# A change to a kernel

A Trainium2 kernel in raw Bass. Each change is traced through the code before it is run; then its result is given, and at the end why.

## The inputs

From the reference program:

~~~python
D_MODEL = 1024
BATCH = 1
SEQ = 1024
DEPTH = 2
GRID_W = 64
CTX_LEN = 256
MLA_HEADS = 8
MLA_NOPE = 64
MLA_ROPE = 32
MLA_V = 64
MLA_QK = MLA_NOPE + MLA_ROPE
MLA_WIDTH = MLA_HEADS * MLA_V
Q_RANK = 256
KV_RANK = 128
SC_WIDTH = 256
SC_K = 3
CF_WIDTH = 256
CF_K = 31
D_MIX = MLA_WIDTH + SC_WIDTH + CF_WIDTH
IN_SPLITS = (Q_RANK, KV_RANK, MLA_ROPE, MLA_WIDTH, SC_WIDTH, SC_WIDTH, SC_WIDTH, SC_WIDTH, 2 * CF_WIDTH, CF_WIDTH)
D_IN = Q_RANK + KV_RANK + MLA_ROPE + MLA_WIDTH + 4 * SC_WIDTH + 3 * CF_WIDTH
ROPE_THETA = 10000.0
Q_BLOCK = 128
EPS = 1e-6
LN_EPS = 1e-5
DEPTH_2 = 1
N_MOD = 6
ADA_SCALE = 0.5
DN_ALPHA = (2 * DEPTH_2) ** 0.25
DN_BETA = (8 * DEPTH_2) ** -0.25
SSD_HEADS = 8
SSD_HEAD_DIM = 64
SSD_INNER = SSD_HEADS * SSD_HEAD_DIM
SSD_GROUPS = 2
SSD_STATE = 128
SSD_CONV = 3
SSD_CHUNK = 128
SSD_XBC = SSD_INNER + 2 * SSD_GROUPS * SSD_STATE
RWKV_HEADS = 4
RWKV_HEAD_DIM = 64
RWKV_WIDTH = RWKV_HEADS * RWKV_HEAD_DIM
RWKV_DECAY_LORA = 64
GLA_HEADS = 4
def setup_inputs(seed=0):
    out = dict(first_inputs(seed))
    for name, value in second_inputs(seed + 1).items():
        if name != "x":
            out[name + "_2"] = value
    return out
def setup_inputs(seed=0):
    import zlib
    import numpy as np
    out = dict(_drawn_inputs(seed))
    spreads = {}
    factors = {'ctx': 3.96,
     'q_norm_w': 8.0,
     'kv_norm_w': 6.849,
     'q_head_norm_w': 8.0,
     'k_head_norm_w': 8.0,
     'cf_conv_b': 5.34,
     'cf_ln_w': 6.617,
     'cf_ln_b': 7.927,
     'cf_pw_b': 4.92,
     'ctx_2': 5.488,
     'c_ctx_2': 6.443,
     'ssd_conv_b_2': 23.3,
     'ssd_dt_bias_2': 81.76,
     'ssd_a_log_2': 2.678,
     'ssd_d_2': 38.528,
     'ssd_norm_w_2': 13.641,
     'rwkv_w2_2': 8.0,
     'rwkv_a0_2': 8.0,
     'rwkv_a2_2': 4.832,
     'rwkv_kk_2': 25.874,
     'rwkv_ka_2': 4.675,
     'rwkv_rk_2': 4.234,
     'rwkv_lnx_w_2': 36.89,
     'rwkv_lnx_b_2': 200.0,
     'gla_gu_2': 5.805,
     'gla_gb_2': 4.408,
     'gla_norm_w_2': 29.616,
     'ln2_b_2': 2.804}
    for name, (base, spread) in spreads.items():
        noise = np.random.default_rng([zlib.crc32(name.encode()), seed]).standard_normal(out[name].shape)
        drawn = base * np.exp(spread * noise) if base else spread * noise
        out[name] = jnp.asarray(drawn.astype(out[name].dtype))
    for name, factor in factors.items():
        out[name] = (out[name] * factor).astype(out[name].dtype)
    return out
~~~

## The kernel

This version passes the check below. Parts that the changes do not touch are left out, as marked.

~~~python
from contextlib import ExitStack, nullcontext
import numpy as np
import concourse.bass as bass
from concourse import mybir
F32 = mybir.dt.float32
U32 = mybir.dt.uint32
I32 = mybir.dt.int32
ALU = mybir.AluOpType
ACT = mybir.ActivationFunctionType
AX = mybir.AxisListType
P = 128
NCTX = 256
NX = 1024
T = NCTX + NX
NT = T // P
D = 1024
KT = D // P
# ... lines 18 to 25 left out
GRIDW = 64
RCH = 64
GCH = 32
XR, HR, ST, WB, WORK, VEC = 0, 10240, 20480, 24576, 24576, 49200
# ... lines 30 to 35 left out
    parts, at, n = [], {}, 0
# ... lines 37 to 42 left out
        at[name] = (n, a.shape[1])
# ... lines 44 to 66 left out
    for name, C, scale in (("r", RCH, -np.exp(-0.5)), ("g", GCH, 1.0)):
# ... lines 68 to 99 left out
    at, n = {}, 0
    for name, a, l in COLUMNS:
        at[name] = n
# ... lines 103 to 113 left out
    def __init__(self, sem, known, dry):
        self.sem, self.n, self.known, self.dry = sem, 0, known, dry
    def of(self, *scope):
        return Points(self, scope)
class Points:
    def __init__(self, count, scope):
        self.count, self.scope, self.mine = count, scope, 0
    def hit(self, *name):
        c = self.count
        c.n += 1
        self.mine = c.n
        if name:
            c.known[self.scope + name] = c.n
        return c.sem
    def note(self, *name):
        self.count.known[self.scope + name] = self.mine
    def has(self, *name):
        return self.scope + name in self.count.known
    def at(self, *name):
        c = self.count
        return c.sem, (1 if c.dry else c.known[self.scope + name])
    def own(self):
        return self.count.sem, self.mine or max(self.count.n, 1)
class Landing:
    def __init__(self, sems, known, dry):
        self.sems, self.n, self.known, self.dry, self.told = sems, 0, known, dry, 0
# ... lines 140 to 143 left out
    def hit(self, *name):
        i, r = self.n % len(self.sems), self.n // len(self.sems)
        self.n += 1
        self.known[name] = (i, 16 * (r + 1))
        return self.sems[i]
    def at(self, *name):
        i, v = (0, 16) if self.dry else self.known[name]
        return self.sems[i], v
# ... lines 152 to 174 left out
def staged(*lanes):
    lanes, t = sorted(lanes, key=lambda x: x[0]), 0
    while lanes:
        for lane in list(lanes):
            if lane[0] <= t and next(lane[1], "end") == "end":
                lanes.remove(lane)
        t += 1
def steps(g):
    for _ in g:
        pass
def paced(g, counts):
    for n in counts:
        for _ in range(n):
# ... lines 188 to 190 left out
def build(nc, A, out):
    with ExitStack() as ctx:
        sem = lambda name: ctx.enter_context(nc.semaphore(name))
        ar = ctx.enter_context(nc.sbuf_tensor("arena", [P, ARENA], F32))
# ... lines 195 to 209 left out
def program(nc, A, B, out, ar, ps, sems, known, pe, dve, act, pool, sp):
    dry = nc is None
    count = lambda name: Count(sems[name], known.setdefault(name, {}), dry)
    TC, VC, SC, GC = (count(f"{n}_done") for n in ("tensor", "vector", "scalar", "gpsimd"))
    landing = lambda name: Landing(sems[name], known.setdefault(name, {}), dry)
    ld, st = landing("loaded"), landing("stored")
    points = lambda *s: (TC.of(*s), VC.of(*s), SC.of(*s), GC.of(*s))
# ... lines 217 to 230 left out
    def bank(b, n=512, p=P):
        return ps[0:p, 512 * b:512 * b + n]
    _, cat = host_constants()
# ... lines 234 to 238 left out
    ident, ones = cm("id"), cm("ones")
    V0 = CONST - A["columns"]
    cols = {name: V0 + o for name, o in A["column_at"].items()}
    def col(name, j=0, n=1):
        return reg(cols[name] + j, n)
# ... lines 244 to 247 left out
    X = reg(XR, 10240).rearrange("p (k t) -> p k t", k=KT)
    H = reg(HR, 10240).rearrange("p (k t) -> p k t", k=KT)
    class modulation:
        def __init__(self, S, wdram, bias, cn, ccn, n, wbuf, nbuf, dst, columns):
            self.a = (S, wdram, bias, cn, ccn, n, wbuf, nbuf, dst)
            self.nblk, self.nj = n // 512, n // P
            self.cs = reg(ACOL - 16, 16).rearrange("p (k c) -> p k c", c=2)
            self.row = reg(wbuf + 4096 * nbuf, 512)
            self.m = dst
            self.columns = columns
            self.groups = [(r, min(4, self.nblk - r)) for r in range(0, self.nblk, 4)]
# ... lines 259 to 276 left out
        def scalar(self, e):
            S, cn, ccn = self.a[0], self.a[3], self.a[4]
            Tn, Vn, Sn, Gn = points(S)
            e.activation(self.cs[:, :, 0], col(cn, 0, 8), ACT.Silu).then_inc(Sn.hit(), 1)
            e.activation(self.cs[:, :, 1], col(ccn, 0, 8), ACT.Silu).then_inc(Sn.hit("silu"), 1)
            for r, nb in self.groups:
                for _ in range(KT // 2 + 1):
                    yield
            yield
# ... lines 286 to 337 left out
        def __init__(self, S, src, blocks):
            self.S, self.src, self.blocks = S, src, blocks
# ... lines 340 to 346 left out
        def __init__(self, sq, rs, mean, banks, opened=None, per_lane=0):
            self.sq, self.rs, self.mean, self.banks, self.opened = sq, rs, mean, banks, opened
            self.lanes, self.drawn, self.per_lane = [], [], per_lane
# ... lines 350 to 361 left out
        def __init__(self, S, src, dst, centre, eps, acol, scol, block, room, there, columns=lambda e: None, quick=False):
            self.S, self.src, self.dst, self.centre, self.eps, self.acol, self.scol = S, src, dst, centre, eps, acol, scol
            self.t0, self.n = block
            self.room, self.there, self.columns = room, there, columns
            self.q = len(room.lanes)
            self.before = room.lanes[-1] if room.lanes else None
            room.lanes.append(self)
            self.sq = [room.buffer(self, k) for k in range(KT)]
            self.base = dst if centre else src
            self.bank, self.quick = room.banks[self.q % 2], quick
# ... lines 372 to 427 left out
            e.tensor_scalar(rs, self.bank[:, 0:n], 1.0 / D, self.eps, ALU.mult, ALU.add).then_inc(Vn.hit("var"), 1)
# ... lines 429 to 434 left out
                e.tensor_tensor(self.part(self.dst, k), self.part(self.base, k), rs, ALU.mult).then_inc(Vn.hit("scaled", k), 1)
# ... lines 436 to 492 left out
            self.stores = [n for n, t in enumerate(self.tiles) if t[1]["kind"] not in ("pad", "four")]
            self.place = {n: q for q, n in enumerate(self.stores)}
    def job(kind, name, w, n0, n1, func=None, **more):
        return dict(kind=kind, name=name, w=w, n0=n0, n1=n1, func=func, **more)
# ... lines 497 to 499 left out
        def __init__(self, S, plan, src, norms, after, fine=None):
            self.S, self.plan, self.src, self.after = S, plan, src, after
            self.norms = {lane.t0: lane for lane in norms}
            self.stage = [reg(ST + 512 * i, 512) for i in range(8)]
            self.fine = len(plan.tiles) if fine is None else fine
            assert fine is None or fine % 4 == 0
        def bank(self, n):
            return bank(n % 4 if n < self.fine else n % 2)
# ... lines 508 to 522 left out
        def staged(self, n):
            p, f = self.shape(n)
            return self.stage[self.plan.place[n] % 8][0:p, 0:f]
# ... lines 526 to 627 left out
    def row_bcast(e, dst, src1, *name):
        ld.turn(e)
        e.dma_start(dst, src1.partition_broadcast(P)).then_inc(ld.hit(*name), 16)
# ... lines 631 to 875 left out
            e.tensor_tensor(qt_, qt_, hs.unsqueeze(2).broadcast_to([P, HN, QK]), ALU.mult).then_inc(Vn.hit("scaled", n), 1)
# ... lines 877 to 898 left out
    class first_into:
# ... lines 900 to 945 left out
        def convolutions(self, e):
            l, last, cbuf = self.l, self.last, self.cbuf
            Vn = VC.of(self.S)
            ready = lambda name: SC.of(self.S).at("out", self.plan.ends[name])
# ... lines 950 to 1013 left out
    class out_project:
        def __init__(self, S, wdram, blocks, m, ready):
            self.S, self.wdram, self.m, self.ready = S, wdram, m, ready
            self.tiles = [(b, k) for b in blocks for k in range(KT)]
# ... lines 1018 to 1026 left out
        def tensor(self, e):
            Tn, Vn, Sn, Gn = points(self.S)
            for n, (b, k) in enumerate(self.tiles):
                t0, nn = b
                if k == 0:
                    self.ready(e, b)
                if n < KT and k % 4 == 0:
                    e.wait_ge(*ld.at(self.S, "w", k // 4))
                if n >= 4:
                    e.wait_ge(*Vn.at("added", self.tiles[n - 4][0][0], self.tiles[n - 4][1]))
                w = self.half(k // 4)[:, :, P * (k % 4):P * (k % 4) + P]
                for q in range(KT):
                    i = e.matmul(bank(n % 4)[:, 0:nn], w[:, q, :], H[:, q, t0:t0 + nn], start=q == 0, stop=q == KT - 1)
                i.then_inc(Tn.hit("mm", t0, k), 1)
                Tn.note("half", k // 4)
                yield
        def vector(self, e, x_ready=None):
            Tn, Vn, Sn, Gn = points(self.S)
            for n, (b, k) in enumerate(self.tiles):
                (t0, nn), c_ = b, int(b[0] < NCTX)
                if x_ready:
                    x_ready(e, b, k)
                e.wait_ge(*Tn.at("mm", t0, k))
                e.scalar_tensor_tensor(X[:, k, t0:t0 + nn], bank(n % 4)[:, 0:nn], self.m[:, 16 + k, c_:c_ + 1], X[:, k, t0:t0 + nn],
                                       ALU.mult, ALU.add).then_inc(Vn.hit("added", t0, k), 1)
                yield
    class conv_end:
        def __init__(self, l, last, cbuf, plan):
            self.l, self.cbuf, self.plan, self.S, self.IN = l, cbuf, plan, f"conv{l}", f"layer{l}in"
            self.lo, self.hi = (XO, XO + NX) if last else (CO, XO + NX)
            self.c_gate, self.b_gate, self.z = ([cbuf[nm, 0], cbuf[nm, 1]] for nm in ("ca", "sc", "cg"))
            self.mean, self.rs = cbuf["tmp"][:, 0:512], cbuf["tmp"][:, 512:1024]
            self.sq = [cbuf["sb", 0][:, 0:512], cbuf["sb", 0][:, 512:1024]]
            self.pw = reg(CB + 11 * PW, 512).rearrange("p (k n) -> p k n", k=2)
            self.blocks = TB3[1:] if last else TB3
            self.segs = [(b[0] + (CO if b[0] < NCTX else XO - NCTX), b[1]) for b in self.blocks]
# ... lines 1063 to 1065 left out
        def vector(self, e):
# ... lines 1067 to 1073 left out
                e.tensor_tensor(y[:, lo:hi], y[:, lo:hi], b_[:, lo:hi], ALU.mult).then_inc(Vn.hit("gated"), 1)
            for si, (t0, n) in enumerate(self.segs):
                mean, rs = self.mean[:, 0:n], self.rs[:, 0:n]
# ... lines 1077 to 1085 left out
                e.tensor_scalar(rs, bank(7)[:, 0:n], 1.0 / 256, 1e-5, ALU.mult, ALU.add).then_inc(Vn.hit("var", si), 1)
# ... lines 1087 to 1090 left out
                    e.tensor_tensor(z[ft][:, t0:t0 + n], z[ft][:, t0:t0 + n], rs, ALU.mult).then_inc(Vn.hit("scaled", si, ft), 1)
# ... lines 1092 to 1135 left out
        def scalar(self, e):
# ... lines 1137 to 1139 left out
            for si, (t0, n) in enumerate(self.segs):
                rs = self.rs[:, 0:n]
# ... lines 1142 to 1167 left out
    def attention(l, last):
        S = f"att{l}"
        Tn, Vn, Sn, Gn = points(S)
# ... lines 1171 to 1187 left out
        items = [(ti, hp + i) for ti, hp in pairs for i in range(2)]
        N = len(items)
# ... lines 1190 to 1193 left out
        def before(n, q, step=1):
            return next((i for i in range(n - step, -1, -step) if q < len(parts(i))), None)
        def halves(m):
            nk = keys(2 * m)
# ... lines 1198 to 1226 left out
        def core_tensor(e):
# ... lines 1228 to 1244 left out
            def products(m, half):
                b, nk = value(m), keys(2 * m)
# ... lines 1247 to 1303 left out
                    e.tensor_tensor(H[:, 0:4, tok], H[:, 0:4, tok], gab[r % 2], ALU.mult).then_inc(Vn.hit("gated", r), 1)
# ... lines 1305 to 1337 left out
        final = parts(N - 1)[-1][0]
        class ended:
# ... lines 1340 to 1343 left out
            def all(self, e):
                e.wait_ge(*Tn.at("value", N // 2 - 1))
                e.wait_ge(*Vn.at("gated", len(seq) - 1))
                e.wait_ge(*Sn.at("turn", N - 1, final))
# ... lines 1348 to 1354 left out
    order = [list(range(NT)), [1, 0] + list(range(NT - 1, 1, -1))]
    h8 = lambda a: a.rearrange("p (h n) -> p h n", h=8)
    h4 = lambda a: a.rearrange("p (h n) -> p h n", h=4)
    v8 = lambda a: a.rearrange("p (g n) -> p g n", g=8)
    class Bump:
        def __init__(self, o):
            self.o = o
# ... lines 1362 to 1366 left out
    class Slots:
        def __init__(self, banks):
            self.banks, self.uses = banks, []
# ... lines 1370 to 1373 left out
        def of(self, *use):
            return self.banks[self.uses.index(use) % len(self.banks)]
        def free(self, e, Vn, Sn, *use):
            q = self.uses.index(use) - len(self.banks)
            if q >= 0 and self.uses[q] is None:
                q -= len(self.banks)
            if q >= 0:
# ... lines 1381 to 1387 stand in the diff
        bt = al(2560).rearrange("p (j n) -> p j n", j=NT)
        Y = al(4096).rearrange("p (j n) -> p j n", j=8)
# ... lines 1390 to 1392 left out
        dtb, alg, dsk = al(16), al(16), al(8)
        xer, yo = [al(512), al(512)], al(512)
# ... lines 1395 to 1401 stand in the diff
        assert al.o <= CB
        al = Bump(before)
        gd, gu, gb_, gtmp = al(1280), al(128), [al(128), al(128)], al(2560)
        al = Bump(CB)
# ... lines 1406 to 1415 stand in the diff
        inflows = [n for n, (step, d) in enumerate(items) if step < NT - 1]
# ... lines 1417 to 1422 stand in the diff
            return xp[i][:, o:o + P]
        def hb(a, d, ti, full=True):
            o = (160 * d if full else 0) + 16 * ti + 8 * d
            return a[:, o:o + 8].unsqueeze(2).broadcast_to([P, 8, 64])
        def load_sync(e):
# ... lines 1428 to 1430 left out
            for d in range(2):
                load(gd[32 * d:32 * d + 16, :], B["gd_d"][16 * d:16 * d + 16, :], gla, "gd", d)
                load(gu[32 * d:32 * d + 16, :], A["gla_gu_2"][0, d], gla, "gu", d)
                row_bcast(e, gb_[d], A["gla_gb_2"][0, d], gla, "gb", d)
            load(v3(dtt), B["dt_d"].rearrange("(j p) n -> p j n", p=P), ssd, "dt")
            row_bcast(e, dtb, A["ssd_dt_bias_2"][0].rearrange("a b -> (a b)"), ssd, "dtb")
            row_bcast(e, alg, A["ssd_a_log_2"][0].rearrange("a b -> (a b)"), ssd, "alg")
# ... lines 1438 to 1446 stand in the diff
            for d in range(2):
                e.wait_ge(*ld.at(gla, "gd", d))
                e.wait_ge(*ld.at(gla, "gu", d))
# ... lines 1450 to 1454 left out
            for ti in range(NT):
                if ti >= 2:
                    e.wait_ge(*Sn.at("xs", ti - 2))
                for k in range(4):
                    op = e.transpose(bank(ti % 2)[:, P * k:P * k + P], fm(k, ti), ident)
                op.then_inc(Tn.hit("xs", ti), 1)
# ... lines 1461 to 1466 left out
            e.wait_ge(*Sn.at("xs", NT - 1))
# ... lines 1468 to 1472 left out
            e.wait_ge(*Vn.at("gla"))
# ... lines 1474 to 1482 left out
        def prepare_vector(e):
# ... lines 1484 to 1518 left out
            e.tensor_scalar(gla_, gla_, 1.0 / 16.0, None, ALU.mult).then_inc(Vn.hit("gla"), 1)
            e.wait_ge(*Tn.at("xs", NT - 1))
            for d in range(2):
                e.memset(sets[d]["qx"], 0.0).then_inc(Vn.hit(), 1)
                e.memset(sets[d]["kx"], 0.0).then_inc(Vn.hit("blank"), 1)
# ... lines 1524 to 1530 stand in the diff
            g3 = lambda a, n: a.rearrange("p (j n) -> p j n", n=n)
            for d in range(2):
# ... lines 1533 to 1537 left out
                e.tensor_tensor(gg_[:, :, lo_c:lo_c + 3], gg_[:, :, lo_c:lo_c + 3], gs_[:, :, lo_n:lo_n + 3], ALU.mult).then_inc(Vn.hit("ready"), 1)
            e.wait_ge(*Vn.own())
        def prepare_scalar(e):
            Tn, Vn, Sn, Gn = points("prep")
            for ti in range(2):
                e.wait_ge(*Tn.at("xs", ti))
                e.activation(xs[:, ti, :], bank(ti % 2), ACT.Copy).then_inc(Sn.hit("xs", ti), 1)
# ... lines 1545 to 1548 left out
            e.wait_ge(*ld.at(ssd, "alg"))
            e.activation(alg, alg, ACT.Exp).then_inc(Sn.hit("alg"), 1)
            for ti in range(2, NT):
                e.wait_ge(*Tn.at("xs", ti))
                e.activation(xs[:, ti, :], bank(ti % 2), ACT.Copy).then_inc(Sn.hit("xs", ti), 1)
# ... lines 1554 to 1558 left out
            e.activation(ea, ps[:, 0:320], ACT.Exp).then_inc(Sn.hit(), 1)
            e.activation(ed, ps[:, 512:832], ACT.Exp).then_inc(Sn.hit(), 1)
# ... lines 1561 to 1569 stand in the diff
            def vector(self, e):
                Tn, Vn, Sn, Gn = points(ssd)
                prep = VC.of("prep")
                def entering(n):
                    step, d = items[n]
                    if n >= 2:
                        e.wait_ge(*Tn.at("in", n - 2))
                    e.tensor_tensor(h8(xer[n % 2]), h8(xs[:, order[d][step], :]), hb(dte, d, order[d][step]), ALU.mult).then_inc(Vn.hit("x", n), 1)
                entering(0)
                for n, (step, d) in enumerate(items):
# ... lines 1580 to 1584 left out
                    if n in inflows:
                        e.wait_ge(*(Vn if n >= 2 else prep).at("state", n - 2))
                        e.tensor_tensor(h8(SS[d]), h8(SS[d]), hb(et_, d, ti, False), ALU.mult).then_inc(Vn.hit(), 1)
                        e.wait_ge(*Tn.at("in", n))
                        e.wait_ge(*Vn.own())
                        e.tensor_tensor(SS[d], SS[d], bank(1), ALU.add).then_inc(Vn.hit("state", n), 1)
                    yield
                    if n in offs:
                        e.tensor_tensor(h8(yo), h8(bank(0)), hb(ea, d, ti), ALU.mult).then_inc(Vn.hit("out", n), 1)
                        after_adder(e, ti, Vn, "Y", ti, d)
                        e.wait_ge(*Vn.own())
                        e.tensor_tensor(Y[:, ti - 2, :], Y[:, ti - 2, :], yo, ALU.add).then_inc(Vn.hit("Y", ti, d), 1)
# ... lines 1597 to 1617 left out
        class chunks32:
            def __init__(self, n):
                self.n, (self.step, self.d) = n, items[n]
                self.ti = order[self.d][self.step]
                self.want = n in outs
                self.b = sets[n % 2]
                self.A, self.B, self.C = bank(4 + n % 2), bank(6), bank(7)
                self.q, self.k, self.v = QK4[:, self.ti, 0:128], QK4[:, self.ti, 128:256], QK4[:, self.ti, 256:512]
                self.wanted = [m for m in outs if m < n]
                self.same = [m for m in self.wanted if m % 2 == n % 2]
# ... lines 1628 to 1692 left out
                e.tensor_scalar(at(b["st"], cs[0]), GSd, GS[:, go + 4 + cs[0]:go + 5 + cs[0]], None, ALU.mult).then_inc(Vn.hit(), 1)
# ... lines 1694 to 1696 left out
                    e.scalar_tensor_tensor(dst, at(b["st"], c), GG[:, 40 * d + 4 * ti + c:40 * d + 4 * ti + c + 1], at(b["ds"], c), ALU.mult, ALU.add).then_inc(Vn.hit("state"), 1)
# ... lines 1698 to 1731 left out
        class inside:
            def __init__(self, r):
                self.r, self.ti = r, inner[r]
                self.seg, self.y = bank(2), bank(3)
# ... lines 1736 to 1770 left out
            def vector(self, e):
# ... lines 1772 to 1785 left out
                for u in range(4):
                    e.wait_ge(*Sn.at("exp", u))
                    e.tensor_tensor(h4(md[u]), h4(md[u]), gm[u].unsqueeze(1).broadcast_to([P, 4, P]), ALU.mult).then_inc(Vn.hit("m", u), 1)
# ... lines 1789 to 1792 left out
                e.tensor_tensor(Y[:, ti - 2, :], Y[:, ti - 2, :], self.y, ALU.add).then_inc(Vn.hit("sum"), 1)
                yield
            def scalar(self, e):
                r, ti = self.r, self.ti
                Tn, Vn, Sn, Gn = points("inside", r)
                def wide(u):
# ... lines 1799 to 1801 left out
                    elif r:
                        e.wait_ge(*self.last(TC, ("seg", u + 2)))
                    for h in range(4):
                        lac = 16 * ti + 8 * d + 4 * g + h
                        e.activation(lh[u % 2][:, P * h:P * h + P], masks[d][1], ACT.Copy, scale=la[:, lac:lac + 1]).then_inc(Sn.hit("lh", u), 1)
                wide(0)
                yield
                for u in range(4):
                    if u < 3:
                        wide(u + 1)
                    e.wait_ge(*Tn.at("seg", u))
                    if r:
# ... lines 1814 to 1945 stand in the diff
        RK = al(10240).rearrange("p (j n) -> p j n", j=NT)
        R, K, V, KK = (RK[:, :, 256 * i:256 * i + 256] for i in range(4))
        Y = al(2048).rearrange("p (j n) -> p j n", j=8)
        lo_ = [al(1280) for _ in range(3)]
# ... lines 1950 to 1956 left out
        met = []
        for ti in (ti for step in zip(*order) for ti in step):
            if ti not in met:
                met.append(ti)
        def scan_sync(e):
            def load(dst, src, *name):
                ld.turn(e)
                e.dma_start(dst, src).then_inc(ld.hit(mix, *name), 16)
            srcs = [A["rwkv_w0_2"][0, 0], A["rwkv_a0_2"][0, 0], A["rwkv_w0_2"][0, 1], A["rwkv_a0_2"][0, 1], None, A["rwkv_ka_2"][0],
# ... lines 1966 to 1981 stand in the diff
            step, d = items[n]
            if next(i for i, (s_, f) in enumerate(items) if order[f][s_] == order[d][step]) == n:
                e.wait_ge(*ld.at(mix, "tile", order[d][step]))
        al.o = mark
# ... lines 1986 to 1991 left out
        items = [(step, d) for step in range(NT) for d in range(2)]
        wanted = lambda step, d: order[d][step] >= 2
        class lane:
            def __init__(self, i):
# ... lines 1996 to 2024 left out
        def pre_tensor(e, n):
            Tn, Vn, Sn, Gn = points("rwkv_scan")
            step, d = items[n]
# ... lines 2028 to 2118 left out
        def pre_vector(e, n):
            Tn, Vn, Sn, Gn = points("rwkv_scan")
            step, d = items[n]
# ... lines 2122 to 2178 left out
        def pre_scalar(e, n):
            Tn, Vn, Sn, Gn = points("rwkv_scan")
            step, d = items[n]
# ... lines 2182 to 2220 left out
        def pre_gpsimd(e, n):
            Tn, Vn, Sn, Gn = points("rwkv_scan")
            step, d = items[n]
# ... lines 2224 to 2252 left out
        class chain:
            def __init__(self, d):
                self.zeros = al(768)
                self.Z, self.zt = self.zeros[:, 0:256], [self.zeros[:, 256:512], self.zeros[:, 512:768]]
                self.U = al(256)
                self.bank = bank(6 + d)
                self.chunks = (0, 1) if d == 0 else (1, 0)
        chains = [chain(0), chain(1)]
        last_chunk = lambda step, ci: step == NT - 1 and ci == 1
        def chain_tensor(e, n):
            Tn, Vn, Sn, Gn = points("rwkv_scan")
            step, d = items[n]
# ... lines 2265 to 2301 left out
        def chain_vector(e, n):
            Tn, Vn, Sn, Gn = points("rwkv_scan")
            step, d = items[n]
            b, s, ti, want = lanes[n % 3], chains[d], order[d][step], wanted(step, d)
            there = 2 * order[1 - d].index(ti) + 1 - d
            def scaled(ci):
                c = s.chunks[ci]
                e.wait_ge(*Vn.own())
                e.tensor_tensor(z3(s.zt[ci]), z3(s.Z), b.gsv[:, :, 2 + c:3 + c].broadcast_to([P, 2, P]), ALU.mult).then_inc(Vn.hit("zt", n, ci), 1)
# ... lines 2311 to 2332 left out
            if want:
# ... lines 2334 to 2336 left out
                e.tensor_tensor(Y[:, ti - 2, :], Y[:, ti - 2, :], s.bank[:, 0:256], ALU.add).then_inc(Vn.hit("chain_end", n), 1)
            yield
        def stages(pre, then=None):
            lanes_ = [(PERIOD * n, pre(n)) for n in range(len(items))]
            return lanes_ + [(PERIOD * n + LONG, then(n)) for n in range(len(items))] if then else lanes_
        def clear(e):
            Tn, Vn, Sn, Gn = points("rwkv_scan")
            for s in chains:
                e.memset(s.zeros, 0.0).then_inc(Vn.hit(), 1)
# ... lines 2346 to 2352 stand in the diff
        staged(*stages(lambda n: pre_scalar(act, n)))
        staged(*stages(lambda n: pre_gpsimd(pool, n)))
        gate()
        al.o = mark
        t1, t2, sq = ([al(1024), al(1024)] for _ in range(3))
        ybuf = [al(1024), al(1024)]
        mean, root = [al(16), al(16)], [al(16), al(16)]
# ... lines 2360 to 2366 left out
        def end_vector(e):
            Tn, Vn, Sn, Gn = points(end)
            for i in range(2):
                y = heads(flat(Y[:, 4 * i:4 * i + 4, :]))
                e.tensor_reduce(mean[i], y, AX.X, ALU.add).then_inc(Vn.hit(), 1)
# ... lines 2372 to 2380 left out
                e.tensor_scalar(root[i], root[i], 1.0 / 64, 64e-5, ALU.mult, ALU.add).then_inc(Vn.hit("var", i), 1)
# ... lines 2382 to 2431 left out
    def moe_sparse(m2):
# ... lines 2433 to 2438 left out
        al = Bump(6144 * SLOTS)
# ... lines 2440 to 2444 left out
        al = Bump(20480)
# ... lines 2446 to 2800 left out
                    e.tensor_tensor(sog[p % 2], sog[p % 2], xst[p % 2], ALU.add).then_inc(Vn.hit("sum", p), 1)
# ... lines 2802 to 2804 left out
        al = Bump(mark)
# ... lines 2806 to 2810 left out
        og = [al(1024) for _ in range(3)]
# ... lines 2812 to 3028 left out
                e.tensor_scalar(sd[:, i:i + 1], mv[:, 2 * i + 1:2 * i + 2], 1.0, 1e-5, ALU.mult, ALU.add).then_inc(Vn.hit("var", i), 1)
# ... lines 3030 to 3069 left out
        first.prep.kept_after = outp.there
# ... lines 3071 to 3085 left out
        for g, at, of in ((0, 0, 8), (2, 8, 32)):
# ... lines 3087 to 3089 left out
    class mixing:
        ORDER = [2, 3, 0, 1, 4, 5, 6, 7, 8]
        def __init__(self, plan, strips, slot):
# ... lines 3093 to 3116 left out
        def vector(self, e):
# ... lines 3118 to 3126 left out
            e.tensor_tensor(cc_[:, 9:18], cc_[:, 9:18], mu(3), ALU.subtract).then_inc(Vn.hit("own"), 1)
            def mix(n):
# ... lines 3129 to 3131 left out
                og, ag = o[:, NCTX:T].rearrange("p (r c) -> p r c", c=GRIDW), grid.rearrange("p (r c) -> p r c", c=GRIDW)
# ... lines 3133 to 3153 left out
                e.tensor_reduce(self.norms, heads(self.sq), AX.X, ALU.add).then_inc(Vn.hit("sum", n), 1)
# ... lines 3155 to 3323 left out
    def third_out():
# ... lines 3325 to 3331 left out
        def sync(e):
# ... lines 3333 to 3335 left out
            def before(b):
                ld.turn(e)
                e.dma_start(X[:, :, b[0]:b[0] + b[1]], B["x_d"][:, b[0]:b[0] + b[1]].rearrange("(k p) t -> p k t", p=P)).then_inc(ld.hit("out2", "x", b[0]), 16)
# ... lines 3339 to 3347 left out
        staged((0, outp.vector(dve, x_ready)), *lanes(lambda lane: lane.vector(dve)))
        staged(*lanes(lambda lane: lane.scalar(act)))
    beginning()
    gate()
    first_to_second(attention(0, False))
# ... lines 3353 to 3360 stand in the diff
NAMES = ['w_mod', 'w_in', 'w_uq', 'w_ukv',
         'q_head_norm_w', 'k_head_norm_w', 'cf_pw_w',
# ... lines 3363 to 3369 stand in the diff
    for name in NAMES:
        a = np.ascontiguousarray(inputs[name])
        arrays[f"in_{name}"] = a
        args[name] = nc.dram_tensor(f"in_{name}", a.shape, F32, kind="ExternalInput").ap()
    args["column_at"], args["columns"] = host_columns({name: inputs[name].shape for _, name, _ in COLUMNS})
# ... lines 3375 to 3391 left out
~~~

## The check

Each version is built for the chip and then run in the instruction-level simulator with its race detector on. The run must end, and the outputs must be finite and agree with the reference within bounds. A version can fail by a data race, a semaphore race, a deadlock, NaN or inf, wrong values, a read of memory that it has not written, or a refusal by the build. The simulator fills memory that was never written with NaN and refuses most reads of bytes that still belong to an earlier tile.

## Change 1, to the kernel above

~~~diff
--- before.py
+++ after.py
@@ -1381,7 +1381,7 @@
                 for c in (Vn, Sn):
                     if c.has("free", *self.uses[q]):
                         e.wait_ge(*c.at("free", *self.uses[q]))
-    def mixers():
+    def mixers(after):
         ssd, gla = "ssd", "gla"
         al = Bump(0)
         xs = al(5120).rearrange("p (j n) -> p j n", j=NT)
@@ -1395,7 +1395,7 @@
         before = al.o
         lh, md, gm = [al(512), al(512)], [al(512) for _ in range(4)], [al(128) for _ in range(4)]
         xde = [al(512), al(512)]
-        end_of = [dict(y=al(512), z=al(512), t=al(512), s=al(8)) for _ in range(2)]
+        end_of = [dict(z=al(512), t=al(512), q=al(256)) for _ in range(2)]
         QK4 = al(5120).rearrange("p (j n) -> p j n", j=NT)
         og = al(2048).rearrange("p (j n) -> p j n", j=8)
         GS, GG, GSt = al(160), al(80), [al(64), al(64)]
@@ -1406,10 +1406,11 @@
         sets = [dict(acs=al(128), q=al(128), k=al(128), kT=al(128), qx=al(512), kx=al(512), sc=al(512), st=al(256), ds=al(256)) for _ in range(2)]
         assert al.o <= CB + 4 * PW
         al = Bump(CB)
-        gend = [dict(a=al(256), b=al(256), t=al(256), s=al(4)) for _ in range(2)]
+        gend = [al(256), al(256)]
         al = Bump(CB + 8 * PW)
         GY = al(2048).rearrange("p (j n) -> p j n", j=8)
         gla_ = al(2560)
+        ssd_w, gla_w, S = al(512), al(256), al(48)
         lav = gla_.rearrange("p (d j n) -> p d j n", d=2, j=NT)
         v3 = lambda a: a.rearrange("p (j n) -> p j n", j=NT)
         items = [(step, d) for step in range(NT) for d in range(2)]
@@ -1417,6 +1418,7 @@
         outs = [n for n, (step, d) in enumerate(items) if order[d][step] >= 2]
         offs = [n for n in outs if items[n][0]]
         inner = [5, 6, 4, 7, 3, 8, 2, 9]
+        final = [max(n for n, (step, d) in enumerate(items) if order[d][step] == ti) for ti in inner]
         masks = ((cm("le"), cm("gt"), cm("le")), (cm("ge"), cm("lt"), cm("ge")))
         def fm(i, ti):
             o = (CO if ti < 2 else XO - NCTX) + P * ti
@@ -1438,9 +1440,11 @@
             row_bcast(e, dsk, A["ssd_d_2"][0], ssd, "dsk")
             load(QK4, B["g_d"].rearrange("(j p) n -> p j n", p=P), gla, "qk")
             load(og, B["og_d"][NCTX:T, :].rearrange("(j p) n -> p j n", p=P), gla, "og")
+            row_bcast(e, gla_w, A["gla_norm_w_2"][0], gla, "w")
+            row_bcast(e, ssd_w, A["ssd_norm_w_2"][0], ssd, "w")
             for r, ti in enumerate(inner):
                 if r >= 2:
-                    e.wait_ge(*VC.of("ends").at("z", r - 2))
+                    e.wait_ge(*GC.of("ends").at("z", r - 2))
                 load(end_of[r % 2]["z"], B["z_d"][P * ti:P * ti + P, :], "ends", "z", r)
         def prepare_tensor(e):
             Tn, Vn, Sn, Gn = points("prep")
@@ -1524,7 +1528,6 @@
                 e.memset(GSt[d], 0.0).then_inc(Vn.hit(), 1)
                 e.memset(SS[d], 0.0).then_inc(Vn.hit("state", d - 2), 1)
             e.memset(GY, 0.0).then_inc(Vn.hit(), 1)
-            e.memset(Y, 0.0).then_inc(Vn.hit(), 1)
             e.wait_ge(*Sn.at("decays"))
             e.tensor_tensor(dte.rearrange("p (d n) -> p d n", d=2), ed.rearrange("p (d n) -> p d n", d=2), dtt.unsqueeze(1).broadcast_to([P, 2, 160]), ALU.mult).then_inc(Vn.hit(), 1)
             e.wait_ge(*Sn.at("sums"))
@@ -1561,9 +1564,18 @@
             e.activation(et_, ps[:, 1024:1184], ACT.Exp).then_inc(Sn.hit("decays"), 1)
             e.wait_ge(*Tn.at("sums"))
             e.activation(GS, bank(7)[:, 0:160], ACT.Exp).then_inc(Sn.hit("sums"), 1)
+        def prepare_gpsimd(e):
+            Tn, Vn, Sn, Gn = points("prep")
+            e.wait_ge(*ld.at(ssd, "dsk"))
+            for ti in (5, 2, 9, 6, 3, 8, 4, 7):
+                e.wait_ge(*Sn.at("xs", ti))
+                e.tensor_tensor(h8(Y[:, ti - 2, :]), h8(xs[:, ti, :]), dsk.unsqueeze(2).broadcast_to([P, 8, 64]), ALU.mult).then_inc(Gn.hit("Y", ti), 1)
+            e.wait_ge(*ld.at(gla, "og"))
+            e.wait_ge(*ld.at(gla, "w"))
+            e.tensor_tensor(og, og, gla_w.unsqueeze(1).broadcast_to([P, 8, 256]), ALU.mult).then_inc(Gn.hit("og"), 1)
         adders = {}
         def after_adder(e, ti, Vn, *name):
-            before, what = adders.get(ti, (VC.of("prep"), ("ready",)))
+            before, what = adders.get(ti, (GC.of("prep"), ("Y", ti)))
             e.wait_ge(*before.at(*what))
             adders[ti] = Vn, name
         class states:
@@ -1814,132 +1826,124 @@
                         e.wait_ge(*self.last(TC, ("yh", u // 2)))
                     e.activation(md[u], self.seg, ACT.Exp).then_inc(Sn.hit("exp", u), 1)
                     yield
-        class ssd_end:
-            def __init__(self, r):
-                self.r, self.ti, self.b = r, inner[r], end_of[r % 2]
-            def vector(self, e):
-                Tn, Vn, Sn, Gn = points("ends")
-                r, ti, b = self.r, self.ti, self.b
-                if r >= 2:
-                    e.wait_ge(*Tn.at("out", r - 2))
-                e.tensor_tensor(h8(b["y"]), h8(xs[:, ti, :]), dsk.unsqueeze(2).broadcast_to([P, 8, 64]), ALU.mult).then_inc(Vn.hit(), 1)
-                for d in range(2):
-                    if VC.of(ssd).has("Y", ti, d):
-                        e.wait_ge(*VC.of(ssd).at("Y", ti, d))
-                e.wait_ge(*VC.of("inside", r).at("sum"))
-                e.wait_ge(*Vn.own())
-                e.tensor_tensor(b["y"], b["y"], Y[:, ti - 2, :], ALU.add).then_inc(Vn.hit(), 1)
-                e.wait_ge(*ld.at("ends", "z", r))
-                e.wait_ge(*Vn.own())
-                e.tensor_tensor(b["y"], b["y"], b["z"], ALU.mult).then_inc(Vn.hit("z", r), 1)
-                yield
-                e.wait_ge(*Sn.at("square", r))
-                e.tensor_scalar(b["s"][:, 0:2], b["s"][:, 0:2], 1.0 / 256, 1e-5, ALU.mult, ALU.add).then_inc(Vn.hit("var", r), 1)
-                yield
-                e.wait_ge(*Sn.at("root", r))
-                e.reciprocal(b["s"][:, 0:2], b["s"][:, 0:2]).then_inc(Vn.hit("rs", r), 1)
-                yield
-            def scalar(self, e):
-                Tn, Vn, Sn, Gn = points("ends")
-                r, ti, b = self.r, self.ti, self.b
-                e.wait_ge(*Vn.at("z", r))
+        def gated(e, r):
+            Tn, Vn, Sn, Gn = points("ends")
+            ti = inner[r]
+            for d in range(2):
+                if VC.of(ssd).has("Y", ti, d):
+                    e.wait_ge(*VC.of(ssd).at("Y", ti, d))
+            e.wait_ge(*VC.of("inside", r).at("sum"))
+            e.wait_ge(*ld.at("ends", "z", r))
+            e.tensor_tensor(Y[:, ti - 2, :], Y[:, ti - 2, :], end_of[r % 2]["z"], ALU.mult).then_inc(Gn.hit("z", r), 1)
+        def squared(e, r):
+            Tn, Vn, Sn, Gn = points("ends")
+            y = GY[:, inner[r] - 2, :]
+            e.wait_ge(*VC.of("scan", final[r]).at("y"))
+            if r >= 2:
+                e.wait_ge(*Vn.at("sum", r - 2))
+            e.tensor_tensor(end_of[r % 2]["q"], y, y, ALU.mult).then_inc(Gn.hit("square", r), 1)
+            e.wait_ge(*Gn.own())
+            e.tensor_tensor(y, y, og[:, inner[r] - 2, :], ALU.mult).then_inc(Gn.hit("gla", r), 1)
+        def ends_gpsimd(e):
+            by = [(max(5 * r + 7, 2 * final[r] + 1), 0, r) for r in range(8)] + [(2 * final[r] + 5, 1, r) for r in range(8)]
+            for _, kind, r in sorted(by):
+                (gated, squared)[kind](e, r)
+        def squares_scalar(e, r):
+            Tn, Vn, Sn, Gn = points("ends")
+            e.wait_ge(*Gn.at("z", r))
+            for g in range(2):
+                e.activation(end_of[r % 2]["t"][:, 256 * g:256 * g + 256], Y[:, inner[r] - 2, 256 * g:256 * g + 256], ACT.Square, scale=0.5, accum_out=S[:, 6 * r + g:6 * r + g + 1]).then_inc(Sn.hit("square", r), 1)
+            yield
+        def sums_vector(e, r):
+            Tn, Vn, Sn, Gn = points("ends")
+            e.wait_ge(*Gn.at("square", r))
+            e.tensor_reduce(S[:, 6 * r + 2:6 * r + 6], h4(end_of[r % 2]["q"]), AX.X, ALU.add).then_inc(Vn.hit("sum", r), 1)
+            yield
+        groups = [(0, 6), (6, 8)]
+        def roots_scalar(e, i):
+            Tn, Vn, Sn, Gn = points("ends")
+            a, b = groups[i]
+            e.wait_ge(*Vn.at("var", i))
+            e.activation(S[:, 6 * a:6 * b], S[:, 6 * a:6 * b], ACT.Sqrt).then_inc(Sn.hit("root", i), 1)
+            yield
+        def ends_vector(e):
+            Tn, Vn, Sn, Gn = points("ends")
+            def variances(i):
+                a, b = groups[i]
+                e.wait_ge(*Sn.at("square", b - 1))
+                e.wait_ge(*Vn.at("sum", b - 1))
+                e.tensor_scalar(S[:, 6 * a:6 * b], S[:, 6 * a:6 * b], 1.0 / 64, 1e-5, ALU.mult, ALU.add).then_inc(Vn.hit("var", i), 1)
+            def inverse(i):
+                a, b = groups[i]
+                e.wait_ge(*Sn.at("root", i))
+                e.reciprocal(S[:, 6 * a:6 * b], S[:, 6 * a:6 * b]).then_inc(Vn.hit("rs", i), 1)
+            def scaled(r):
+                y, gy = Y[:, inner[r] - 2, :], GY[:, inner[r] - 2, :]
+                e.wait_ge(*Vn.at("rs", int(r >= 6)))
                 for g in range(2):
-                    e.activation(Y[:, ti - 2, 256 * g:256 * g + 256], b["y"][:, 256 * g:256 * g + 256], ACT.Square, accum_out=b["s"][:, g:g + 1]).then_inc(Sn.hit("square", r), 1)
-                yield
-                e.wait_ge(*Vn.at("var", r))
-                e.activation(b["s"][:, 0:2], b["s"][:, 0:2], ACT.Sqrt).then_inc(Sn.hit("root", r), 1)
-                yield
-                e.wait_ge(*Vn.at("rs", r))
-                for g in range(2):
-                    e.activation(b["y"][:, 256 * g:256 * g + 256], b["y"][:, 256 * g:256 * g + 256], ACT.Copy, scale=b["s"][:, g:g + 1]).then_inc(Sn.hit("y", r), 1)
-                yield
-                e.wait_ge(*Tn.at("out", r))
-                if r >= 2:
-                    e.wait_ge(*st.at("ends", "y", r - 2))
-                for k in range(4):
-                    e.activation(b["t"][:, P * k:P * k + P], bank(r % 2)[:, P * k:P * k + P], ACT.Copy, scale=col("ssd_norm_w", k)).then_inc(Sn.hit("out", r), 1)
-                yield
-            def tensor(self, e):
-                Tn, Vn, Sn, Gn = points("ends")
-                r, b = self.r, self.b
-                yield
-                yield
-                e.wait_ge(*Sn.at("y", r))
+                    c = slice(256 * g, 256 * g + 256)
+                    e.scalar_tensor_tensor(y[:, c], y[:, c], S[:, 6 * r + g:6 * r + g + 1], ssd_w[:, c], ALU.mult, ALU.mult).then_inc(Vn.hit("ssd", r), 1)
+                e.wait_ge(*Gn.at("gla", r))
+                e.tensor_tensor(h4(gy), h4(gy), S[:, 6 * r + 2:6 * r + 6].unsqueeze(2).broadcast_to([P, 4, 64]), ALU.mult).then_inc(Vn.hit("gla", r), 1)
+            variances(0)
+            yield
+            e.wait_ge(*ld.at(ssd, "w"))
+            inverse(0), scaled(0)
+            yield
+            for r in (1, 2, 3):
+                scaled(r)
+            steps(sums_vector(e, 6)), steps(sums_vector(e, 7))
+            variances(1)
+            scaled(4)
+            inverse(1)
+            for r in (5, 6, 7):
+                scaled(r)
+            yield
+        def ends_tensor(e):
+            Tn, Vn, Sn, Gn = points("ends")
+            for r, ti in enumerate(inner):
                 if r >= 2:
                     e.wait_ge(*Sn.at("out", r - 2))
-                for k in range(4):
-                    op = e.transpose(bank(r % 2)[:, P * k:P * k + P], b["y"][:, P * k:P * k + P], ident)
-                op.then_inc(Tn.hit("out", r), 1)
-                yield
-        class gla_end:
-            def __init__(self, r):
-                self.r, self.ti, self.b = r, inner[r], gend[r % 2]
-            def vector(self, e):
-                Tn, Vn, Sn, Gn = points("gends")
-                r, ti, b = self.r, self.ti, self.b
-                y = GY[:, ti - 2, :]
-                if r == 0:
-                    e.wait_ge(*ld.at(gla, "og"))
-                    e.wait_ge(*TC.of("scan", len(items) - 1).at("y"))
-                    e.wait_ge(*VC.of("scan", len(items) - 1).at("y"))
-                e.tensor_tensor(b["b"], y, y, ALU.mult).then_inc(Vn.hit(), 1)
-                e.wait_ge(*Vn.own())
-                e.tensor_reduce(b["s"], h4(b["b"]), AX.X, ALU.add).then_inc(Vn.hit(), 1)
-                e.wait_ge(*Vn.own())
-                e.tensor_scalar(b["s"], b["s"], 1.0 / 64, 1e-5, ALU.mult, ALU.add).then_inc(Vn.hit("var", r), 1)
-                yield
-                e.wait_ge(*Sn.at("root", r))
-                e.reciprocal(b["s"], b["s"]).then_inc(Vn.hit(), 1)
+                for name, nk, b, y in (("ssd", 4, r % 2, Y), ("gla", 2, 4 + r % 2, GY)):
+                    e.wait_ge(*Vn.at(name, r))
+                    for k in range(nk):
+                        op = e.transpose(bank(b)[:, P * k:P * k + P], y[:, ti - 2, P * k:P * k + P], ident)
+                    op.then_inc(Tn.hit(name, r), 1)
+        def ends_scalar(e):
+            Tn, Vn, Sn, Gn = points("ends")
+            for r in range(8):
                 if r >= 2:
-                    e.wait_ge(*Tn.at("out", r - 2))
-                e.tensor_tensor(b["a"], y, og[:, ti - 2, :], ALU.mult).then_inc(Vn.hit(), 1)
-                e.wait_ge(*Vn.own())
-                e.tensor_tensor(h4(b["a"]), h4(b["a"]), b["s"].unsqueeze(2).broadcast_to([P, 4, 64]), ALU.mult).then_inc(Vn.hit("y", r), 1)
-                yield
-            def scalar(self, e):
-                Tn, Vn, Sn, Gn = points("gends")
-                r, b = self.r, self.b
-                e.wait_ge(*Vn.at("var", r))
-                e.activation(b["s"], b["s"], ACT.Sqrt).then_inc(Sn.hit("root", r), 1)
-                yield
-                yield
-                e.wait_ge(*Tn.at("out", r))
-                if r >= 2:
-                    e.wait_ge(*st.at("gends", "y", r - 2))
-                for k in range(2):
-                    e.activation(b["t"][:, P * k:P * k + P], bank(4 + r % 2)[:, P * k:P * k + P], ACT.Copy, scale=col("gla_norm_w", k)).then_inc(Sn.hit("out", r), 1)
-                yield
-            def tensor(self, e):
-                Tn, Vn, Sn, Gn = points("gends")
-                r, b = self.r, self.b
-                yield
-                e.wait_ge(*Vn.at("y", r))
-                if r >= 2:
-                    e.wait_ge(*Sn.at("out", r - 2))
-                for k in range(2):
-                    op = e.transpose(bank(4 + r % 2)[:, P * k:P * k + P], b["a"][:, P * k:P * k + P], ident)
-                op.then_inc(Tn.hit("out", r), 1)
-                yield
+                    e.wait_ge(*st.at("ssd", "y", r - 2))
+                    e.wait_ge(*st.at("gla", "y", r - 2))
+                e.wait_ge(*Tn.at("ssd", r))
+                e.activation(end_of[r % 2]["t"], bank(r % 2), ACT.Copy).then_inc(Sn.hit("ssd", r), 1)
+                e.wait_ge(*Tn.at("gla", r))
+                e.activation(gend[r % 2], bank(4 + r % 2)[:, 0:256], ACT.Copy).then_inc(Sn.hit("gla", r), 1)
+                Sn.note("out", r)
         def store_turned(e, S, r, row0, nk, buf):
-            e.wait_ge(*SC.of(S).at("out", r))
+            e.wait_ge(*SC.of("ends").at(S, r))
             st.turn(e)
             e.dma_start(y_d[row0:row0 + P * nk, P * inner[r]:P * inner[r] + P].rearrange("(k p) t -> p k t", p=P),
                         buf[:, 0:P * nk].rearrange("p (k t) -> p k t", k=nk)).then_inc(st.hit(S, "y", r), 16)
         state = states()
         scans = [(2 * n, chunks32(n)) for n in range(len(items))]
         inners = [(5 * r, inside(r)) for r in range(8)]
-        ends = [(2 * r, o) for r in range(8) for o in (ssd_end(r), gla_end(r))]
+        when = lambda r: max(5 * r + 7, 2 * final[r] + 1) + 2
         load_sync(sp)
-        prepare_tensor(pe), prepare_vector(dve), prepare_scalar(act)
+        prepare_tensor(pe), prepare_vector(dve), prepare_scalar(act), prepare_gpsimd(pool)
         staged((0, state.tensor(pe)), *[(s, o.tensor(pe)) for s, o in scans + inners])
-        staged((0, state.vector(dve)), *[(s, o.vector(dve)) for s, o in scans + inners])
-        staged(*[(s, o.scalar(act)) for s, o in scans + inners])
-        staged(*[(s, o.tensor(pe)) for s, o in ends])
-        staged(*[(s, o.vector(dve)) for s, o in ends])
-        staged(*[(s, o.scalar(act)) for s, o in ends])
+        staged((0, state.vector(dve)), *[(s, o.vector(dve)) for s, o in scans + inners],
+               *[(2 * final[r] + 6, sums_vector(dve, r)) for r in range(6)], (41, ends_vector(dve)))
+        staged(*[(s, o.scalar(act)) for s, o in scans + inners], *[(when(r), squares_scalar(act, r)) for r in range(7)],
+               (41, roots_scalar(act, 0)), (when(7), squares_scalar(act, 7)), (45, roots_scalar(act, 1)))
+        ends_gpsimd(pool)
+        ends_tensor(pe)
+        ends_scalar(act)
         for r in range(8):
-            store_turned(pool, "ends", r, 0, 4, end_of[r % 2]["t"])
-            store_turned(pool, "gends", r, 768, 2, gend[r % 2]["t"])
+            store_turned(pool, "ssd", r, 0, 4, end_of[r % 2]["t"])
+            store_turned(pool, "gla", r, 768, 2, gend[r % 2])
+        sp.wait_ge(*VC.of("inside", 7).at("sum"))
+        next(after)
         gate()
     def rwkv():
         al = Bump(0)
@@ -1966,16 +1970,21 @@
                     A["rwkv_rk_2"][0].rearrange("a b -> (a b)"), A["rwkv_lnx_w_2"][0], A["rwkv_lnx_b_2"][0]]
             parameter = lambda i: row_bcast(e, rb[i], srcs[i], mix, "row", i)
             tile = lambda ti: load(RK[:, ti, :], B["rk_d"][P * ti:P * ti + P, :], "tile", ti)
+            assert all(RK.shape[2] * (ti + 1) <= 7680 for ti in met[0:3])
             for i, (nm, dst) in enumerate((("w2", w2), ("a2", a2))):
                 load(lo_[i], B["lo_d"][P * i:P * i + P, :], "lo", i)
                 load(dst, A[f"rwkv_{nm}_2"][0].rearrange("a k n -> (a k) n"), nm)
             parameter(0), parameter(1), parameter(5), tile(met[0])
-            parameter(2), parameter(3), parameter(6), tile(met[1])
-            for ti in met[2:]:
+            parameter(2), parameter(3), parameter(6), tile(met[1]), tile(met[2])
+            yield
+            for ti in met[3:]:
                 tile(ti)
             load(lo_[2], B["lo_d"][256:384, :], "lo", 2)
             load(g2, A["rwkv_g2_2"][0], "g2")
             parameter(7), parameter(8)
+        loads = scan_sync(sp)
+        next(loads)
+        yield
         def there(e, n, *parameters):
             for i in parameters if n < 2 else ():
                 e.wait_ge(*ld.at(mix, "row", i))
@@ -2346,7 +2355,7 @@
             e.memset(BS, 0.0).then_inc(Vn.hit(), 1)
             e.memset(Y, 0.0).then_inc(Vn.hit(), 1)
             e.wait_ge(*Vn.own())
-        scan_sync(sp)
+        steps(loads)
         clear(dve)
         staged(*stages(lambda n: pre_tensor(pe, n), lambda n: chain_tensor(pe, n)))
         staged(*stages(lambda n: pre_vector(dve, n), lambda n: chain_vector(dve, n)))
@@ -3353,8 +3362,9 @@
     gate()
     second_to_third(attention(1, True))
     gate()
-    mixers()
-    rwkv()
+    scan = rwkv()
+    mixers(scan)
+    steps(scan)
     third_out()
     gate()
     moe_sparse(m2)
@@ -3363,7 +3373,7 @@
          'w_out', 'ada_w_2', 'w_in_2',
          'ssd_dt_bias_2', 'ssd_a_log_2', 'ssd_d_2', 'rwkv_w0_2', 'rwkv_w2_2',
          'rwkv_a0_2', 'rwkv_a2_2', 'rwkv_g2_2', 'rwkv_kk_2', 'rwkv_ka_2', 'rwkv_rk_2', 'rwkv_lnx_w_2',
-         'rwkv_lnx_b_2', 'gla_gu_2', 'gla_gb_2', 'w_out_2', 'ln2_w_2', 'ln2_b_2',
+         'rwkv_lnx_b_2', 'gla_gu_2', 'gla_gb_2', 'ssd_norm_w_2', 'gla_norm_w_2', 'w_out_2', 'ln2_w_2', 'ln2_b_2',
          'router_w_2', 'router_b_2', 'sh_w1_2', 'sh_w3_2', 'sh_w2_2']
 def make(nc, inputs):
     arrays, args = {}, {}
~~~

### Trace

1. Hunks in order.
- `mixers(after)` takes a generator. `end_of` becomes z 512, t 512, q 256 (1280 words, was 1544). `gend` becomes two 256-word buffers. `ssd_w` 512, `gla_w` 256 and `S` 48 follow `gla_`.
- `final` is added. sp loads the two norm weights, and the z loads now wait on GC.
- DVE's `memset(Y)` goes. Pool writes Y = xs·dsk in `prepare_gpsimd` and scales `og`. `after_adder` starts from Pool's Y.
- The end classes become Pool `gated`/`squared`, ACT `squares_scalar`/`roots_scalar`, DVE `sums_vector`/`ends_vector`, and `ends_tensor`/`ends_scalar` on banks 0, 1, 4, 5.
- `rwkv` becomes a generator whose first loads go out before the gate of `mixers`. `NAMES` gains two names.

2. Space. `end_of` shrinks by 528 words, so `assert al.o <= CB` only gains room. The 816 new words end at CB + 8·PW + 5424. The definitions of CB, PW and ARENA are left out, so no total can be formed.

3. Is Y written before its first add? Pool covers ti 5, 2, 9, 6, 3, 8, 4, 7, which is every index 2..9. Each write waits on `ld.at(ssd, "dsk")` and `Sn.at("xs", ti)`. The first adder waits on `GC.of("prep")`, `("Y", ti)`. The page on GPSIMD bars only PSUM; xs, dsk and Y are SBUF. The line `adders.get(ti, (GC.of("prep"), ("Y", ti)))` closes it.

4. The arithmetic. `Square` with `scale=0.5` sums y²/4, and 1/64 of that is Σy²/256. The four GLA heads use Σ/64. Both get 1e-5, so one `tensor_scalar` over `S[:, 6a:6b]` is right for all six columns. The weights are applied along the free axis before the transposes, replacing `scale=col(...)`. The values agree.

5. `final` by hand. order[0] puts ti at n = 2·ti; order[1] = [1, 0, 9, ..., 2] puts it at n = 2·(11−ti)+1. For inner 5, 6, 4, 7, 3, 8, 2, 9 the maxima are 13, 12, 15, 14, 17, 16, 19, 18. They are not monotone: each odd r comes before the even r below it.

6. Pool order. Gated keys for r=0..7 are 27, 25, 31, 29, 35, 33, 39, 42; squared keys are 31, 29, 35, 33, 39, 37, 43, 41. Sorted: g1, g0, g3, q1, g2, q0, g5, q3, g4, q2, q5, g6, q4, q7, g7, q6. Can the z loads lock? Load 2 waits z0 and load 3 waits z1, both issued before g3. Load 4 needs z2 and load 5 needs z3, both issued before g5. Loads 6 and 7 need z4 and z5, before g6 and g7. No cycle.

7. Pool on its own data. `squared` squares GY, waits `Gn.own()`, then multiplies by `og`. That count is above the `og` hit of the prep, so the scaled `og` has landed too. The q slots wait on `Vn.at("sum", r - 2)`. This closes.

8. Now the waits in front of `variances(0)`. It reads `S[:, 0:36]`, written by ACT squares r=0..5 and DVE sums r=0..5, and waits `Sn.at("square", b - 1)` and `Vn.at("sum", b - 1)` with b − 1 = 5. Is r=5 the last of the six on either engine?
- ACT starts at `when(r)`: r=0..5 give 29, 27, 33, 31, 37, 35. Square 4 (37) is issued after square 5 (35).
- DVE starts at `2 * final[r] + 6`: 32, 30, 36, 34, 40, 38. Sum 4 (40) is issued after sum 5 (38).

So the value recorded for r=5 is below that for r=4 on both counters. Columns 24..29 of S (square 4 fills 24 and 25, sum 4 fills 26..29) are not covered by either printed wait.

9. Does something else order square 4? ACT's `exp` of inside 7 (start 35) falls in stages 36..39, and the last two follow square 4. A DVE wait on those exps before stage 41 would cover it, since one counter serves ACT. DVE's inside 7 waits on `exp` for u=0..3, but the yields before that loop are left out. That half may be covered.

10. Does something else order sum 4? It starts at 40 and runs last in stage 40, as `staged` sorts by start. `ends_vector` starts at 41, so only stage-41 pieces of lanes such as inside 7 and scan 19 come between. To help, one must wait on its own later count, or on PE work that itself waited on DVE after sum 4. The key 5r+7 for `gated` puts inside 7's sum near stage 42, after `variances(0)`. The m multiplications as printed wait only on ACT. Scan 19's lines are left out.

Program order does not settle it. The Trainium skill's VectorE page says the drain does not make a same-engine read-after-write safe, with a small `tensor_reduce` result read stale by the next instruction. That is this pair: `tensor_reduce` into `S[:, 26:30]`, then `tensor_scalar` reading it in place. The kernel elsewhere puts `Vn.own()` between such pairs. The second group differs: square 6 starts at 41 and square 7 at 44, and sum 6 precedes sum 7, so its waits name the last one.

11. Remaining places.
- `scaled` waits `rs`, and that chain passes through ACT's root, issued after square 4 and square 6, so Y is free of ACT reads for r ≤ 6. `gla` of Pool is waited on.
- ACT's root 0 follows square 6, which needs g6; g6 needs state n=19 and inside 6, on DVE before stage 42. No lock is seen. Sum 6 needs q6, after g7 and inside 7's sum; both lie before stage 43 on the keys.
- `ends_tensor` waits `Vn.at("ssd", r)` and `("gla", r)`, and `Sn.at("out", r - 2)` for reuse. `ends_scalar` waits on the stores before rewriting t and `gend`.
- The early loads: met[0:3] is 0, 1, 2, so RK words 0..3071 lie over xs. sp waits on inside 7's sum, whose DVE count covers every earlier DVE instruction. The lo and parameter buffers lie above word 12288. `end_of` starts at 17960 plus the left-out allocations, so it is probably clear, though the exact place is not printed.

12. Weighing. The weakest point is `variances(0)`: it waits on r=5 although r=4 is issued last on both ACT and DVE. The DVE half, `tensor_reduce` of r=4 and then `tensor_scalar` over the same columns, has no printed ordering wait. Only left-out lines could supply one. The forecast is a data race on S, with a pass possible if those hidden waits happen to cover sum 4.

Verdict before the run: it fails with a data race (chance of passing: 40 in 100).

### Result

The version failed with a data race.

~~~text
RaceCondition: Single-core race (core 0)
READ(arena) without proper synchronization with prior op WRITE(arena) which is DVE instruction #2394, but this READ is only synchronized with DVE instructions through #2393.
Prior Instruction I-19855 : DVE TensorReduce wait:S[gpsimd_done]>=36 out=[dt.float32@arena_set+48794:[[52900, 128], [1, 4]]] in=[dt.float32@arena_set+21448:[[52900, 128], [64, 4], [1, 64]]] op=AluOpType.add axis=AxisListType.X  update:S[vector_done]++1
Current Instruction I-19865 : DVE TensorScalarPtr wait:S[vector_done]>=2379 out=[dt.float32@arena_set+48768:[[52900, 128], [1, 36]]] in=[dt.float32@arena_set+48768:[[52900, 128], [1, 36]], 0.015625, 0.00001] op0=AluOpType.mult reverse0=False op1=AluOpType.add reverse1=False apply_transpose=False is_tensor_scalar_addr=False is_scalar_tensor_tensor=False is_tensor_tensor_scan=False negate_second_output=False  update:S[vector_done]++1
~~~

## Trying a fix

Step 8 found this: the read of 48768..48803 is `variances(0)` over `S[:, 0:36]`, and the write at 48794 is column 26, the `tensor_reduce` of r=4. The wait at 2379 names sum 5, issued earlier. Both waits are made to cover every r of the group.

~~~diff
--- before.py
+++ after.py
@@ -1871,6 +1871,7 @@
             def variances(i):
                 a, b = groups[i]
-                e.wait_ge(*Sn.at("square", b - 1))
-                e.wait_ge(*Vn.at("sum", b - 1))
+                for r in range(a, b):
+                    e.wait_ge(*Sn.at("square", r))
+                    e.wait_ge(*Vn.at("sum", r))
                 e.tensor_scalar(S[:, 6 * a:6 * b], S[:, 6 * a:6 * b], 1.0 / 64, 1e-5, ALU.mult, ALU.add).then_inc(Vn.hit("var", i), 1)
             def inverse(i):
~~~

The waits now include square 4 and sum 4, the last issued on their engines, so all 36 columns are written before the read. Sum 4 precedes `variances(0)` on DVE, and square 4 needs only the gated tile 4, so no cycle appears. No space or count changes. The remaining risk is a later fault hidden by this stop, chiefly in the closing stages or the early loads over xs, whose neighbours are partly left out. Chance of passing: 83 in 100.

The patched version passed the check.

The run confirms that the added waits remove the reported race and that no deadlock follows; the patched version was not run on a chip. The patch cures the fault: `variances(0)` now awaits sum 4. It gives up no part of the change. The forecast's "square 4 needs only the gated tile 4" is false: square 4 also follows ACT's earlier instructions.

## Why change 1 failed

The deciding rule comes from the message: a read needs a wait that covers the earlier write, on the same engine too, where an explicit drain between the two also serves. Before the change each tile awaited its own squares, and `Vn.own()` stood after each GLA reduction. For a chip this is unclear: the Trainium skill's VectorE page reports stale same-engine reads, but one intervening DVE op removed them, and others likely stand between here.

The trace in hindsight. The forecast was right. Step 8 decided it, and the starts it gives hold on a recount, as do the values of `final` in step 5 and the keys in step 6.

Step 10 overreaches with "read stale by the next instruction. That is this pair". The ids are ten apart, I-19855 and I-19865, and the step itself puts stage-41 pieces between. Its naming of "inside 7 and scan 19" rests on left-out yields. Its "one must wait on its own later count, or on PE work" is too narrow: a wait on ACT or Pool work that had itself waited on sum 4 would serve as well.

Step 9 also rested on left-out lines. The runs leave its suspicion of square 4 open: the message names only the DVE write, and the patched version waits for both halves. The doubt in step 12 about hidden waits closes for sum 4: other synchronisation reached #2393, one short.

To carry over. When one wait on the last index replaces per-item waits over a batch, work out the order in which the items are issued, here from the start keys. Check that the awaited item is the last of the batch on that counter, or that another wait covers the items issued after it.
